# A change to a kernel

A Trainium2 kernel in raw Bass for eight cores. Each change is traced through the code before it is run; then its result is given, and at the end why.

## The inputs

From the reference program:

~~~python
D_MODEL = 2048
BATCH = 1
SEQ = 256
DEPTH = 1
D_MIX = D_MODEL
D_CONV = D_MIX // 2
CONV_GROUPS = 16
CONV_WIDTH = 3
D_MLSTM = D_MIX - D_CONV
MLSTM_HEADS = 4
MLSTM_HEAD_DIM = D_MLSTM // MLSTM_HEADS
MLSTM_CHUNK = 64
N_KEYS = 128
N_EXPERTS = N_KEYS * N_KEYS
PEER_HEADS = 8
PEER_TOPK = 16
D_KEY = 256
PEER_BLOCK = 128
EPS = 1e-6
D_IN_PROJ = 3 * D_CONV + 4 * D_MLSTM + 2 * MLSTM_HEADS
kernel_name = "hymba_conv_mlstm_peer_layer"
_drawn_inputs = setup_inputs
def setup_inputs(seed: int = 0) -> dict:
    key = jax.random.key(seed)
    ks = jax.random.split(key, 16)
    f32 = jnp.float32
    nrm = lambda k, shape, s: jax.random.normal(k, shape, f32) * s
    x = jax.random.normal(ks[0], (BATCH, SEQ, D_MODEL), f32)
    norm_mix_g = 1.0 + nrm(ks[1], (DEPTH, D_MODEL), 0.02)
    w_in = nrm(ks[2], (DEPTH, D_MODEL, D_IN_PROJ), D_MODEL ** -0.5)
    b_igate = nrm(ks[3], (DEPTH, MLSTM_HEADS), 0.1)
    b_fgate = jnp.linspace(3.0, 6.0, MLSTM_HEADS, dtype=f32)[None, :] + nrm(ks[4], (DEPTH, MLSTM_HEADS), 0.1)
    conv_w = nrm(ks[5], (DEPTH, CONV_WIDTH, D_CONV), CONV_WIDTH ** -0.5)
    mlstm_norm_g = 1.0 + nrm(ks[6], (DEPTH, D_MLSTM), 0.02)
    w_out = nrm(ks[7], (DEPTH, D_MIX, D_MODEL), D_MIX ** -0.5)
    norm_ffn_g = 1.0 + nrm(ks[8], (DEPTH, D_MODEL), 0.02)
    w_query = nrm(ks[9], (DEPTH, D_MODEL, PEER_HEADS * D_KEY), D_MODEL ** -0.5)
    sub_keys_1 = nrm(ks[10], (DEPTH, N_KEYS, D_KEY // 2), (D_KEY // 2) ** -0.5)
    sub_keys_2 = nrm(ks[11], (DEPTH, N_KEYS, D_KEY // 2), (D_KEY // 2) ** -0.5)
    expert_u = nrm(ks[12], (DEPTH, N_EXPERTS, D_MODEL), D_MODEL ** -0.5)
    expert_v = nrm(ks[13], (DEPTH, N_EXPERTS, D_MODEL), PEER_HEADS ** -0.5)
    norm_final_g = 1.0 + nrm(ks[14], (D_MODEL,), 0.02)
    return {"x": x, "norm_mix_g": norm_mix_g, "w_in": w_in, "b_igate": b_igate,
            "b_fgate": b_fgate, "conv_w": conv_w, "mlstm_norm_g": mlstm_norm_g,
            "w_out": w_out, "norm_ffn_g": norm_ffn_g, "w_query": w_query,
            "sub_keys_1": sub_keys_1, "sub_keys_2": sub_keys_2, "expert_u": expert_u,
            "expert_v": expert_v, "norm_final_g": norm_final_g}
def setup_inputs(seed=0):
    import zlib
    import numpy as np
    out = dict(_drawn_inputs(seed))
    spreads = {}
    factors = {'b_igate': 200.0, 'mlstm_norm_g': 11.384, 'norm_final_g': 21.516, 'norm_ffn_g': 11.915}
    for name, (base, spread) in spreads.items():
        noise = np.random.default_rng([zlib.crc32(name.encode()), seed]).standard_normal(out[name].shape)
        drawn = base * np.exp(spread * noise) if base else spread * noise
        out[name] = __import__('jax').numpy.asarray(drawn.astype(out[name].dtype))
    for name, factor in factors.items():
        out[name] = (out[name] * factor).astype(out[name].dtype)
    return out
~~~

## The kernel

This version passes the check below. Parts that the changes do not touch are left out, as marked.

~~~python
from contextlib import ExitStack
import concourse.bass as bass
from concourse import mybir
ALU = mybir.AluOpType
ACT = mybir.ActivationFunctionType
AX_X = mybir.AxisListType.X
F32 = mybir.dt.float32
U32 = mybir.dt.uint32
P = 128
CORES = 8
EPS = 1e-6
LOWEST = -3.4028234663852886e38
FAR = 1e30
EXP_FLOOR = -200.0
T, D = 256, 2048
OWN = T // CORES
C = D // P
UC = C // 2
NH, DH = 4, 256
DC, DM = 1024, 1024
NK, DK = 128, 128
PH, TOPK = 8, 16
HALF = TOPK // 2
BLOCK = D // 4
UW = 2048
MATRICES = (("q", 8), ("k", 8), ("cx", 8), ("cc", 8), ("v", 8), ("cb", 8), ("o", 8), ("out", 16),
            ("query0", 8), ("query1", 8))
FIRST = {}
WEIGHT_TILES = 0
# ... lines 30 to 32 left out
SLOTS = 16
SMALL = {}
SMALL_W = 0
# ... lines 36 to 39 left out
def hybrid_layer(nc, x, small, gains, weights, expert_u, expert_v, out):
    with ExitStack() as ctx:
        def sb(name, shape, dt=F32):
            return ctx.enter_context(nc.sbuf_tensor(name, shape, dt))
        def sem(name):
            return ctx.enter_context(nc.semaphore(name))
# ... lines 46 to 50 left out
        G = work[:, 0:D]
        GT = work[:, D:2 * D].rearrange("p (k m) -> p k m", m=P)
# ... lines 53 to 60 left out
        same_token, iota16 = part("same_token"), place[:, 0:TOPK]
# ... lines 62 to 66 left out
        Z, E, LF, F_SUM, A, ONES, VALID = (rows[:, i, :] for i in range(7))
        SEEN_BIAS = rows[:, 3, :]
# ... lines 69 to 72 left out
        mixT = sb("mixT", [P, C, OWN])
        x1, xn2, u_nat = G[:, 0:BLOCK], G[:, BLOCK:2 * BLOCK], G[:, 3 * BLOCK:4 * BLOCK]
        xn2T = G[:, 2 * BLOCK:3 * BLOCK].rearrange("p (c m) -> p c m", m=P)
        mixer = work[:, D:2 * D].rearrange("p (i n) -> p i n", n=T)
# ... lines 77 to 82 left out
        X_SQ, X_MS, X_ROOT, X_INV, X_TMP = (col(2 * i, 2) for i in range(5))
        M_MAX, F_OWN, M_T, LIMIT, NQ, DEN = (col(10 + i) for i in range(6))
        SQ, MS, ROOT, INV, TMP, WARM, EPS_COL = (col(16 + i) for i in range(7))
        area = x_nat[:, :, :].rearrange("p a d -> p (a d)")
        taken = [0]
        def after_window(words):
            taken[0] += words
            assert taken[0] <= 2 * D
            return area[:, taken[0] - words:taken[0]]
# ... lines 92 to 98 left out
        idx_f = after_window(TOPK)
        gate, dots, acts = pairs(TOPK), pairs(TOPK), pairs(TOPK)
        total = after_window(2)
        spread = after_window(2 * TOPK * OWN).rearrange("p (g k t) -> p g k t", g=2, t=OWN)
        idx, v_idx = sb("idx", [P, 2, TOPK], U32), sb("v_idx", [P, 2, TOPK], U32)
        unused = after_window(TOPK)
        products = [xnT[:, i * UC:(i + 1) * UC, :].rearrange("p k t -> p (k t)") for i in range(2)]
        ps = ctx.enter_context(nc.psum_tensor("ps", [P, 8, 512], F32))
        flat = ps[:, :, :].rearrange("p b n -> p (b n)")
        chunks = flat.rearrange("p (k t) -> p k t", t=T)
        x_rep = flat[:, 0:D]
        gathered = [sem(f"gathered{s}") for s in range(SLOTS)]
        landed = [sem(f"landed{s}") for s in range(SLOTS)]
        x_landed = [sem(f"x_landed{a}") for a in range(2)]
        small_landed, gains_landed, out_stored = sem("small_landed"), sem("gains_landed"), sem("out_stored")
        constants, own_taken, own_copied = sem("constants"), sem("own_taken"), sem("own_copied")
        gains_spread, gains_copied = sem("gains_spread"), sem("gains_copied")
        tile_used, dotted, summed = sem("tile_used"), sem("dotted"), sem("summed")
        dve_step, warm = sem("dve_step"), sem("warm")
        x_squared, x_mean, x_root, x_inv, xs_dve, xs_act = (
            sem("x_squared"), sem("x_mean"), sem("x_root"), sem("x_inv"), sem("xs_dve"), sem("xs_act"))
        x_turned, xnT_dve, xnT_act = sem("x_turned"), sem("xnT_dve"), sem("xnT_act")
        gate_w_ready, gates_done, gate_act, gate_dve = (
            sem("gate_w_ready"), sem("gates_done"), sem("gate_act"), sem("gate_dve"))
        q_copied, q_turned, qT_ready = sem("q_copied"), sem("q_turned"), sem("qT_ready")
        G_copied, G_turned, GT_ready, S_done, sw_ready, sw_turned, swT_ready = (
            sem("G_copied"), sem("G_turned"), sem("GT_ready"), sem("S_done"), sem("sw_ready"),
            sem("sw_turned"), sem("swT_ready"))
        sx_done, sxT_ready, h_ready, h_squared, h_mean, h_root = (
            sem("sx_done"), sem("sxT_ready"), sem("h_ready"), sem("h_squared"), sem("h_mean"),
            sem("h_root"))
        cx_copied, u_ready, u_turned, uT_ready = (
            sem("cx_copied"), sem("u_ready"), sem("u_turned"), sem("uT_ready"))
        cb_copied, cb_turned, conv_ready = (
            sem("cb_copied"), sem("cb_turned"), sem("conv_ready"))
        o_ready, ml_ready, ml_turned, mix_ready = (
            sem("o_ready"), sem("ml_ready"), sem("ml_turned"), sem("mix_ready"))
        x1_ready, squared, sum_done, root_done, xn2_ready, xn2_turned, xn2T_ready, rep_done = (
            sem("x1_ready"), sem("squared"), sem("sum_done"), sem("root_done"),
            sem("xn2_ready"), sem("xn2_turned"), sem("xn2T_ready"), sem("rep_done"))
        s_done, s_copied, soft_in, soft_out, idx_ready, acts_ready, v_idx_ready, spread_ready = (
            sem("s_done"), sem("s_copied"), sem("soft_in"), sem("soft_out"), sem("idx_ready"), sem("acts_ready"),
            sem("v_idx_ready"), sem("spread_ready"))
        out_ready = sem("out_ready")
        def slot(n):
            return n % SLOTS
        def wait_landed(eng, n):
            if n < WEIGHT_TILES:
                eng.wait_ge(landed[slot(n)], 16 * (n // SLOTS + 1))
            else:
                eng.wait_ge(gathered[slot(n)], 16 * ((n - WEIGHT_TILES) // SLOTS + 1))
        def u_tile(g, k):
            return WEIGHT_TILES + TOPK * g + k
        def v_tile(g, k):
            return u_tile(g, k) + 2 * TOPK
        def last_of(name):
            return FIRST[name] + dict(MATRICES)[name]
        def free_slot(eng, n):
            before = n - SLOTS
            if before < 0:
                return
            if before < WEIGHT_TILES:
                eng.wait_ge(tile_used, before + 1)
                return
            m = before - WEIGHT_TILES
            if m < 2 * TOPK:
                eng.wait_ge(dotted, m + 1)
            else:
                eng.wait_ge(summed, m - 2 * TOPK + 1)
        with nc.Block() as block:
            @block.sync
            def _(sp):
                for a in range(2):
                    sp.dma_start(x_nat[:, a, :], x[a * P:(a + 1) * P, :]).then_inc(x_landed[a], 16)
                for n in range(WEIGHT_TILES):
                    free_slot(sp, n)
                    sp.dma_start(ring[:, slot(n), :], weights[n]).then_inc(landed[slot(n)], 16)
                sp.wait_ge(out_ready, 1)
                sp.dma_start(out, x1).then_inc(out_stored, 16)
                sp.wait_ge(out_stored, 16)
            @block.gpsimd
            def _(pool):
                pool.memset(ident, 0.0).then_inc(constants, 1)
                pool.iota(place[:, :], [[1, T]], base=0, channel_multiplier=0,
                          allow_small_or_imprecise_dtypes=True).then_inc(constants, 1)
                pool.wait_ge(constants, 2)
                pool.affine_select(out=ident, in_=ident, compare_op=ALU.not_equal, fill=1.0, base=0,
                                   pattern=[[-1, P]], channel_multiplier=1).then_inc(constants, 1)
                pool.wait_ge(small_landed, 16)
                for g in range(2):
                    src = part("gate_w").rearrange("p (k n) -> p k n", k=C)[:, :, g * NH:(g + 1) * NH]
                    nc.gpsimd.tensor_copy(gate_w[:, g, :, :].rearrange("p k (h t) -> p k h t", h=NH),
                                          src.unsqueeze(3).broadcast_to([P, C, NH, OWN])).then_inc(gate_w_ready, 1)
                for g in range(2):
                    for k in range(TOPK):
                        if k % HALF == 0:
                            pool.wait_ge(idx_ready, 2 * g + k // HALF + 1)
                        n = u_tile(g, k)
                        free_slot(pool, n)
                        pool.indirect_dma_start(
                            ring[:, slot(n), :], None, expert_u,
                            bass.IndirectOffsetOnAxis(ap=idx[:, g, k:k + 1], axis=0))\
                            .then_inc(gathered[slot(n)], 16)
                for g in range(2):
                    pool.wait_ge(v_idx_ready, g + 1)
                    for k in range(TOPK):
                        n = v_tile(g, k)
                        free_slot(pool, n)
                        pool.indirect_dma_start(
                            ring[:, slot(n), :], None, expert_v,
                            bass.IndirectOffsetOnAxis(ap=v_idx[:, g, k:k + 1], axis=0),
                            bounds_check=NK * NK - 1, oob_is_err=False).then_inc(gathered[slot(n)], 16)
            @block.tensor
            def _(pe):
                def weight_tile(n):
                    wait_landed(pe, n)
                    return ring[:, slot(n), :]
                def project(name, lhs, groups, bank):
                    rows_of, width = P // groups, 1024 // groups
                    for i in range(8):
                        w = weight_tile(FIRST[name] + i)
                        for kk in range(2):
                            k = 2 * i + kk
                            for g in range(groups):
                                last = nc.tensor.matmul(
                                    ps[g * rows_of:(g + 1) * rows_of, bank, 0:width], lhs(k, g),
                                    w[:, kk * 1024 + g * width:kk * 1024 + (g + 1) * width],
                                    start=k == 0, stop=k == C - 1)
                        last.then_inc(tile_used, 1)
                own = lambda k, g: xnT[:, k, T - OWN:T]
                own_and_before = lambda k, g: xnT[:, k, T - 64:T]
                pe.wait_ge(constants, 3)
                pe.wait_ge(x_landed[1], 16)
                for b in range(4):
                    last = nc.tensor.matmul(ps[b * OWN:(b + 1) * OWN, 7, :], ident[:, P - OWN:P],
                                            x_nat[:, 1, b * BLOCK:(b + 1) * BLOCK], start=True, stop=True)
                last.then_inc(own_taken, 1)
                pe.wait_ge(xs_dve, 1)
                pe.wait_ge(xs_act, 1)
                pe.wait_ge(own_copied, 1)
                for k in range(C):
                    for a in range(2):
                        last = nc.tensor.transpose(chunks[:, k, a * P:(a + 1) * P], x_nat[:, a, k * P:(k + 1) * P], ident)
                    if k % 2 == 1:
                        last.then_inc(x_turned, 1)
                pe.wait_ge(gate_w_ready, 2)
                for g in range(2):
                    for k in range(C):
                        if g == 0 and k % 2 == 0:
                            pe.wait_ge((xnT_dve, xnT_act)[k // 2 % 2], k // 4 * 2 + 2)
                        last = nc.tensor.matmul(ps[:, 0, g * T:(g + 1) * T], gate_w[:, g, k, :], xnT[:, k, :],
                                                start=k == 0, stop=k == C - 1)
                    last.then_inc(gates_done, 1)
                pe.wait_ge(gains_landed, 16)
                for i in range(2):
                    last = nc.tensor.matmul(ps[:, 2 + i, :], gain_rows[:, 2 * BLOCK:], gain_rows[:, i * BLOCK:(i + 1) * BLOCK],
                                            start=True, stop=True)
                last.then_inc(gains_spread, 1)
                project("q", own, NH, 1)
                pe.wait_ge(q_copied, 1)
                for c in range(2):
                    last = nc.tensor.transpose(ps[:, 1, T + c * P:T + (c + 1) * P], q_sb[:, c * P:(c + 1) * P], ident)
                last.then_inc(q_turned, 1)
                def turn_G(j):
                    pe.wait_ge(G_copied, j + 1)
                    if j >= 2:
                        pe.wait_ge(GT_ready, j - 1)
                    for c in range(4):
                        last = nc.tensor.transpose(ps[:, 2 + j % 2, c * P:(c + 1) * P],
                                                   G[:, j * BLOCK + c * P:j * BLOCK + (c + 1) * P], ident)
                    last.then_inc(G_turned, 1)
                pe.wait_ge(qT_ready, 1)
                pe.wait_ge(gains_copied, 2)
                for j in range(4):
                    for c in range(2):
                        w = weight_tile(FIRST["k"] + 2 * j + c)
                        for h in range(NH):
                            last = nc.tensor.matmul(ps[h * OWN:(h + 1) * OWN, 4 + j, :],
                                                    qT[:, c, h * OWN:(h + 1) * OWN],
                                                    w[:, h * BLOCK:(h + 1) * BLOCK], start=c == 0, stop=c == 1)
# ... lines 279 to 282 left out
                for k in range(C):
                    if k % 4 == 0:
                        pe.wait_ge(GT_ready, k // 4 + 1)
                    last = nc.tensor.matmul(ps[:, 1, 0:T], GT[:, k, :], xnT[:, k, :], start=k == 0, stop=k == C - 1)
                last.then_inc(S_done, 1)
                project("cx", own_and_before, 2, 2)
                project("cc", own_and_before, 2, 3)
                pe.wait_ge(sw_ready, 1)
                for a in range(2):
                    last = nc.tensor.transpose(ps[:, 1, T + a * P:T + (a + 1) * P], sw[:, a * P:(a + 1) * P], ident)
                last.then_inc(sw_turned, 1)
                pe.wait_ge(swT_ready, 1)
                for k in range(C):
                    for a in range(2):
                        last = nc.tensor.matmul(ps[:, 4 + k // 4, k % 4 * P:(k % 4 + 1) * P],
                                                x_nat[:, a, k * P:(k + 1) * P], swT[:, a, :],
                                                start=a == 0, stop=a == 1)
                    if k % 4 == 3:
                        last.then_inc(sx_done, 1)
                pe.wait_ge(u_ready, 1)
                for c in range(4):
                    last = nc.tensor.transpose(ps[:, 2, c * P:(c + 1) * P], u_nat[:, c * P:(c + 1) * P], ident)
                last.then_inc(u_turned, 1)
                pe.wait_ge(sxT_ready, 4)
                project("v", lambda k, h: sxT[:, k, h * OWN:(h + 1) * OWN], NH, 0)
                project("cb", own, NH, 1)
                project("o", own, NH, 3)
                pe.wait_ge(cb_copied, 1)
                for c in range(2):
                    last = nc.tensor.transpose(ps[:, 1, T + c * P:T + (c + 1) * P], cb_sb[:, c * P:(c + 1) * P], ident)
                last.then_inc(cb_turned, 1)
                pe.wait_ge(conv_ready, 1)
                for k in range(C):
                    if k == C // 2:
                        pe.wait_ge(ml_ready, 1)
                        for c in range(2):
                            last = nc.tensor.transpose(ps[:, 3, T + c * P:T + (c + 1) * P],
                                                       sig_o[:, c * P:(c + 1) * P], ident)
                        last.then_inc(ml_turned, 1)
                        pe.wait_ge(mix_ready, 1)
                    w = weight_tile(FIRST["out"] + k)
                    for b in range(4):
                        last = nc.tensor.matmul(ps[b * OWN:(b + 1) * OWN, 4, :], mixT[:, k, :],
                                                w[:, b * BLOCK:(b + 1) * BLOCK], start=k == 0, stop=k == C - 1)
                    last.then_inc(tile_used, 1)
                def sum_blocks(r):
                    pe.wait_ge(squared, r + 1)
                    nc.tensor.matmul(ps[:, 5, 0:1], same_token, SQ, start=True, stop=True).then_inc(sum_done, 1)
                sum_blocks(0)
                pe.wait_ge(xn2_ready, 1)
                for c in range(4):
                    last = nc.tensor.transpose(ps[:, 6, c * P:(c + 1) * P], xn2[:, c * P:(c + 1) * P], ident)
                last.then_inc(xn2_turned, 1)
                for b in range(4):
                    last = nc.tensor.matmul(ps[:, b, :], same_token[b * OWN:(b + 1) * OWN, :],
                                            xn2[b * OWN:(b + 1) * OWN, :], start=True, stop=True)
                last.then_inc(rep_done, 1)
                pe.wait_ge(xn2T_ready, 1)
                for g in range(2):
                    project(f"query{g}", lambda k, h: xn2T[:, k % 4, k // 4 * OWN:(k // 4 + 1) * OWN], NH, 4 + g)
                    pe.wait_ge(q_copied, g + 2)
                    for c in range(2):
                        last = nc.tensor.transpose(ps[:, 4 + g, T + c * P:T + (c + 1) * P],
                                                   q_sb[:, c * P:(c + 1) * P], ident)
                    last.then_inc(q_turned, 1)
                    pe.wait_ge(qT_ready, g + 2)
                    for s in range(2):
                        last = nc.tensor.matmul(ps[:, 7 - g, s * NK:(s + 1) * NK], qT[:, s, :], keys[:, s, :],
                                                start=True, stop=True)
                    last.then_inc(s_done, 1)
                nc.tensor.matmul(ps[:, 4, :], ident, x1, start=True, stop=False, skip_group_check=True)
                for g in range(2):
                    pe.wait_ge(spread_ready, g + 1)
                    for k in range(TOPK):
                        v = weight_tile(v_tile(g, k))
                        for b in range(4):
                            last = nc.tensor.matmul(ps[b * OWN:(b + 1) * OWN, 4, :], spread[:, g, k, :],
                                                    v[:, b * BLOCK:(b + 1) * BLOCK], start=False,
                                                    stop=g == 1 and k == TOPK - 1, skip_group_check=True)
                        last.then_inc(summed, 1)
                sum_blocks(1)
            @block.scalar
            def _(act):
                act.dma_start(smalls[:, :], small).then_inc(small_landed, 16)
                act.dma_start(gain_rows, gains).then_inc(gains_landed, 16)
                act.wait_ge(warm, 1)
                nc.scalar.activation(WARM, WARM, ACT.Sqrt).then_inc(warm, 1)
                for a in range(2):
                    act.wait_ge(x_landed[a], 16)
                    nc.scalar.activation(xnT[:, a * UC:(a + 1) * UC, :].rearrange("p k t -> p (k t)"), x_nat[:, a, :], ACT.Square,
                                         accum_out=X_SQ[:, a:a + 1]).then_inc(x_squared, 1)
                act.wait_ge(x_mean, 1)
                nc.scalar.activation(X_ROOT, X_MS, ACT.Sqrt).then_inc(x_root, 1)
                act.wait_ge(x_inv, 1)
                act.wait_ge(own_taken, 1)
                nc.scalar.activation(x_nat[:, 1, :], x_nat[:, 1, :], ACT.Copy, scale=X_INV[:, 1:2]).then_inc(xs_act, 1)
                act.wait_ge(small_landed, 16)
                for k in range(C):
                    if k // 2 % 2 == 1:
                        act.wait_ge(x_turned, k // 2 + 1)
                        nc.scalar.activation(xnT[:, k, :], chunks[:, k, :], ACT.Copy, scale=g_mix[:, k:k + 1])\
                            .then_inc(xnT_act, 1)
                act.wait_ge(gate_dve, 1)
                nc.scalar.activation(E, E, ACT.Exp, scale=-1.0).then_inc(gate_act, 1)
                act.wait_ge(gate_dve, 2)
                nc.scalar.activation(E, E, ACT.Ln).then_inc(gate_act, 1)
                act.wait_ge(gate_dve, 3)
                nc.scalar.activation(LIMIT, M_T, ACT.Exp, scale=-1.0).then_inc(gate_act, 1)
                nc.scalar.activation(E, A, ACT.Exp).then_inc(gate_act, 1)
                act.wait_ge(gains_spread, 1)
# ... lines 393 to 396 left out
                for j in range(4):
                    act.wait_ge(tile_used, FIRST["k"] + 2 * (j + 1))
                    nc.scalar.activation(G[:, j * BLOCK:(j + 1) * BLOCK], ps[:, 4 + j, :], ACT.Copy, scale=DH ** -0.5)\
                        .then_inc(G_copied, 1)
                act.wait_ge(sw_turned, 1)
# ... lines 402 to 404 left out
                nc.scalar.activation(u_nat, ps[:, 2, :], ACT.Copy).then_inc(cx_copied, 1)
                act.wait_ge(u_turned, 1)
                nc.scalar.activation(uT[:, :, :].rearrange("p (b c) t -> p c b t", b=2),
                                     ps[:, 2, :].rearrange("p (c b t) -> p c b t", c=4, b=2), ACT.Copy)\
                    .then_inc(uT_ready, 1)
                act.wait_ge(h_ready, 1)
                nc.scalar.activation(q_sb[:, :], h_sb, ACT.Square, accum_out=SQ).then_inc(h_squared, 1)
                act.wait_ge(h_mean, 1)
                nc.scalar.activation(ROOT, MS, ACT.Sqrt).then_inc(h_root, 1)
                act.wait_ge(tile_used, last_of("cb"))
                nc.scalar.activation(cb_sb, ps[:, 1, 0:T], ACT.Copy).then_inc(cb_copied, 1)
                act.wait_ge(tile_used, last_of("o"))
                nc.scalar.activation(sig_o, ps[:, 3, 0:DH], ACT.Sigmoid).then_inc(o_ready, 1)
                act.wait_ge(o_ready, 1)
                nc.scalar.activation(WARM, WARM, ACT.Sqrt)
                def root_of_mean(r):
                    act.wait_ge(sum_done, r + 1)
                    nc.scalar.activation(ROOT, ps[:, 5, 0:1], ACT.Sqrt, scale=1.0 / D, bias=EPS_COL).then_inc(root_done, 1)
                act.wait_ge(x1_ready, 1)
                nc.scalar.activation(xn2, x1, ACT.Square, accum_out=SQ).then_inc(squared, 1)
                root_of_mean(0)
                for g in range(2):
                    act.wait_ge(tile_used, last_of(f"query{g}"))
                    nc.scalar.activation(q_sb[:, :], ps[:, 4 + g, 0:T], ACT.Copy).then_inc(q_copied, 1)
                    act.wait_ge(s_done, g + 1)
                    nc.scalar.activation(scores[:, :, :].rearrange("p s n -> p (s n)"), ps[:, 7 - g, 0:2 * NK], ACT.Copy)\
                        .then_inc(s_copied, 1)
                    act.wait_ge(soft_in, g + 1)
                    nc.scalar.activation(gate[:, g, :], gate[:, g, :], ACT.Exp).then_inc(soft_out, 1)
                for g in range(2):
                    act.wait_ge(dotted, TOPK * (g + 1))
                    nc.scalar.activation(acts[:, g, :], dots[:, g, :], ACT.Gelu).then_inc(acts_ready, 1)
                nc.scalar.activation(WARM, WARM, ACT.Sqrt)
                act.wait_ge(summed, 2 * TOPK)
                nc.scalar.activation(xn2, ps[:, 4, :], ACT.Square, accum_out=SQ).then_inc(squared, 1)
                root_of_mean(1)
            @block.vector
            def _(dve):
                steps = [0]
                def chain(ins):
                    steps[0] += 1
                    ins.then_inc(dve_step, 1)
                    dve.wait_ge(dve_step, steps[0])
                def inverse_root(ms, root, inv, tmp):
                    chain(nc.vector.reciprocal(inv, root))
                    chain(nc.vector.scalar_tensor_tensor(out=tmp, in0=inv, scalar=-0.5, in1=inv, op0=ALU.mult, op1=ALU.mult))
                    chain(nc.vector.tensor_tensor(tmp, tmp, ms, ALU.mult))
                    chain(nc.vector.scalar_tensor_tensor(out=inv, in0=tmp, scalar=1.5, in1=inv, op0=ALU.add, op1=ALU.mult))
                nc.vector.memset(WARM, 1.0).then_inc(warm, 1)
                nc.vector.memset(EPS_COL, EPS)
                chain(nc.vector.memset(ONES, 1.0))
                dve.wait_ge(own_taken, 1)
                nc.vector.tensor_copy(x_own[:, :], ps[:, 7, :]).then_inc(own_copied, 1)
                dve.wait_ge(x_squared, 2)
                nc.vector.tensor_scalar(X_MS, X_SQ, 1.0 / D, EPS, ALU.mult, ALU.add).then_inc(x_mean, 1)
                dve.wait_ge(x_mean, 1)
                dve.wait_ge(x_root, 1)
# ... lines 462 to 475 left out
                dve.wait_ge(gates_done, 2)
                chain(nc.vector.tensor_scalar(Z, ps[:, 0, T:2 * T], part("b_f"), None, ALU.add))
                nc.vector.scalar_tensor_tensor(out=E, in0=Z, scalar=-1.0, in1=Z, op0=ALU.mult, op1=ALU.max)\
                    .then_inc(gate_dve, 1)
                chain(nc.vector.scalar_tensor_tensor(out=A, in0=ps[:, 0, 0:T], scalar=part("b_i"), in1=SEEN_BIAS,
                                                     op0=ALU.add, op1=ALU.add))
                dve.wait_ge(gate_act, 1)
                nc.vector.tensor_scalar(E, E, 1.0, None, ALU.add).then_inc(gate_dve, 1)
                dve.wait_ge(gate_act, 2)
                chain(nc.vector.scalar_tensor_tensor(out=LF, in0=Z, scalar=0.0, in1=E, op0=ALU.min, op1=ALU.subtract))
                chain(nc.vector.tensor_tensor(LF, LF, VALID, ALU.mult))
                chain(nc.vector.tensor_tensor_scan(F_SUM, ONES, LF, 0.0, ALU.mult, ALU.add))
                chain(nc.vector.tensor_tensor(A, A, F_SUM, ALU.subtract))
                chain(nc.vector.tensor_reduce(M_MAX, A, AX_X, ALU.max))
                chain(nc.vector.tensor_scalar(M_MAX, M_MAX, 0.0, None, ALU.max))
                chain(nc.vector.tensor_tensor(Z[:, 0:OWN], F_SUM[:, T - OWN:T], same_token[:, 0:OWN], ALU.mult))
                chain(nc.vector.tensor_reduce(F_OWN, Z[:, 0:OWN], AX_X, ALU.add))
                chain(nc.vector.tensor_tensor(M_T, F_OWN, M_MAX, ALU.add))
                nc.vector.tensor_scalar(A, A, M_MAX, EXP_FLOOR, ALU.subtract, ALU.max).then_inc(gate_dve, 1)
                dve.wait_ge(q_turned, 1)
# ... lines 496 to 503 left out
                dve.wait_ge(sw_ready, 1)
                chain(nc.vector.tensor_reduce(NQ, sw[:, :], AX_X, ALU.add))
                chain(nc.vector.scalar_tensor_tensor(out=DEN, in0=NQ, scalar=-1.0, in1=NQ, op0=ALU.mult, op1=ALU.max))
                chain(nc.vector.tensor_tensor(DEN, DEN, LIMIT, ALU.max))
# ... lines 508 to 516 left out
                def tap(w, dst):
                    return nc.vector.tensor_tensor(dst, uT[:, :, 30 + w:30 + w + OWN],
                                                   taps[:, w, :].unsqueeze(2).broadcast_to([P, 8, OWN]), ALU.mult)
                dve.wait_ge(uT_ready, 1)
                chain(tap(0, conv_y))
                for w in (1, 2):
                    chain(tap(w, conv_t))
                    chain(nc.vector.tensor_tensor(conv_y, conv_y, conv_t, ALU.add))
                dve.wait_ge(tile_used, last_of("v"))
                nc.vector.tensor_scalar(h_sb, ps[:, 0, 0:DH], DEN, None, ALU.mult).then_inc(h_ready, 1)
                dve.wait_ge(h_squared, 1)
                nc.vector.tensor_scalar(MS, SQ, 1.0 / DH, EPS, ALU.mult, ALU.add).then_inc(h_mean, 1)
                dve.wait_ge(h_mean, 1)
                dve.wait_ge(h_root, 1)
                inverse_root(MS, ROOT, INV, TMP)
                dve.wait_ge(cb_turned, 1)
                nc.vector.tensor_tensor(mixT[:, 0:8, :].rearrange("p (g c) t -> p g c t", c=2),
                                        ps[:, 1, T:2 * T].rearrange("p (c g t) -> p g c t", c=2, g=NH),
                                        conv_y.rearrange("p (g c) t -> p g c t", c=2), ALU.mult)\
                    .then_inc(conv_ready, 1)
                dve.wait_ge(o_ready, 1)
                nc.vector.scalar_tensor_tensor(out=sig_o, in0=h_sb, scalar=INV, in1=sig_o,
                                               op0=ALU.mult, op1=ALU.mult).then_inc(ml_ready, 1)
                dve.wait_ge(ml_turned, 1)
                nc.vector.tensor_tensor(mixT[:, 8:16, :].rearrange("p (h c) t -> p c h t", c=2),
                                        ps[:, 3, T:2 * T].rearrange("p (c h t) -> p c h t", c=2, h=NH),
                                        g_ml.unsqueeze(3).broadcast_to([P, 2, NH, OWN]), ALU.mult).then_inc(mix_ready, 1)
                def inverse_root_of_mean(r):
                    dve.wait_ge(root_done, r + 1)
                    chain(nc.vector.tensor_scalar(MS, ps[:, 5, 0:1], 1.0 / D, EPS, ALU.mult, ALU.add))
                    chain(nc.vector.reciprocal(INV, ROOT))
                    chain(nc.vector.scalar_tensor_tensor(out=TMP, in0=INV, scalar=MS, in1=INV, op0=ALU.mult, op1=ALU.mult))
                    chain(nc.vector.tensor_scalar(TMP, TMP, -0.5, 1.5, ALU.mult, ALU.add))
                dve.wait_ge(tile_used, last_of("out"))
                nc.vector.tensor_tensor(x1, ps[:, 4, :], x_own[:, :], ALU.add).then_inc(x1_ready, 1)
                dve.wait_ge(squared, 1)
                dve.wait_ge(gains_copied, 2)
                chain(nc.vector.tensor_tensor(xn2, x1, g_ffn[:, :], ALU.mult))
                inverse_root_of_mean(0)
                nc.vector.tensor_scalar(xn2, xn2, INV, TMP, ALU.mult, ALU.mult).then_inc(xn2_ready, 1)
                dve.wait_ge(xn2_turned, 1)
                nc.vector.tensor_copy(xn2T[:, :, :].rearrange("p c m -> p (c m)"), ps[:, 6, :]).then_inc(xn2T_ready, 1)
                def top8(groups):
                    for src, values, places, _ in groups:
                        last = nc.vector.max(values[:, 0:HALF], src)
                    chain(last)
                    for src, values, places, _ in groups:
                        last = nc.vector.max_index(places[:, 0:HALF], values[:, 0:HALF], src)
                    return last
                def next8(groups):
                    for src, values, _, spare in groups:
                        last = nc.vector.match_replace(spare, values[:, 0:HALF], src, LOWEST)
                    chain(last)
                    for _, values, _, spare in groups:
                        last = nc.vector.max(values[:, HALF:], spare)
                    chain(last)
                    for _, values, places, spare in groups:
                        last = nc.vector.max_index(places[:, HALF:], values[:, HALF:], spare)
                    return last
                def experts_of(g, i):
                    ks = slice(i * HALF, (i + 1) * HALF)
                    spots = [P, 2, HALF, TOPK]
                    nc.vector.tensor_scalar(half_i[:, 0, ks], best_i[:, ks], 4, None, ALU.logical_shift_right)
# ... lines 580 to 583 left out
                    chain(nc.vector.tensor_tensor(match[:, :, ks, :], match[:, :, ks, :],
                                                  top_f.unsqueeze(2).broadcast_to(spots), ALU.mult))
                    chain(nc.vector.tensor_reduce(found[:, :, ks], match[:, :, ks, :], AX_X, ALU.add))
                    chain(nc.vector.scalar_tensor_tensor(out=idx_f[:, ks], in0=found[:, 0, ks], scalar=float(NK),
                                                         in1=found[:, 1, ks], op0=ALU.mult, op1=ALU.add))
                    nc.vector.tensor_copy(idx[:, g, ks], idx_f[:, ks]).then_inc(idx_ready, 1)
                def query_turned(g):
                    dve.wait_ge(q_turned, g + 2)
                    nc.vector.tensor_copy(qT[:, :, :].rearrange("p c m -> p (c m)"), ps[:, 4 + g, T:2 * T])\
                        .then_inc(qT_ready, 1)
                def choose(g):
# ... lines 595 to 598 left out
                    chain(nc.vector.tensor_tensor(cand.rearrange("p (a b) -> p a b", b=TOPK),
                                                  top_v[:, 0, :].unsqueeze(2).broadcast_to([P, TOPK, TOPK]),
                                                  top_v[:, 1, :].unsqueeze(1).broadcast_to([P, TOPK, TOPK]), ALU.add))
                    nc.vector.tensor_copy(top_f, top_i)
                    by_pair = [(cand, best_v, best_i, left[:, 0, :])]
# ... lines 604 to 609 left out
                    dve.wait_ge(soft_out, g + 1)
                    chain(nc.vector.tensor_reduce(total[:, g:g + 1], gate[:, g, :], AX_X, ALU.add))
                    chain(nc.vector.reciprocal(total[:, g:g + 1], total[:, g:g + 1]))
                    chain(nc.vector.tensor_scalar(gate[:, g, :], gate[:, g, :], total[:, g:g + 1], None, ALU.mult))
                def dot(g, k):
                    n = u_tile(g, k)
                    done = TOPK * g + k
                    if done >= 2:
                        dve.wait_ge(dotted, done - 1)
                    wait_landed(dve, n)
                    u = ring[:, slot(n), :]
                    nc.vector.scalar_tensor_tensor(out=products[k % 2], in0=u, scalar=1.0, in1=x_rep, op0=ALU.mult, op1=ALU.mult,
                                                   accum_out=dots[:, g, k:k + 1]).then_inc(dotted, 1)
                def weigh(g):
                    dve.wait_ge(acts_ready, g + 1)
                    chain(nc.vector.tensor_tensor(acts[:, g, :], acts[:, g, :], gate[:, g, :], ALU.mult))
                    chain(nc.vector.tensor_scalar(unused, acts[:, g, :], 0.0, float(NK * NK), ALU.is_equal, ALU.mult))
                    nc.vector.tensor_tensor(v_idx[:, g, :], unused, idx[:, g, :], ALU.add).then_inc(v_idx_ready, 1)
                    nc.vector.tensor_tensor(spread[:, g, :, :], acts[:, g, :].unsqueeze(2).broadcast_to([P, TOPK, OWN]),
                                            same_token[:, 0:OWN].unsqueeze(1).broadcast_to([P, TOPK, OWN]), ALU.mult)\
                        .then_inc(spread_ready, 1)
                query_turned(0)
                choose(0)
                query_turned(1)
                choose(1)
                dve.wait_ge(rep_done, 1)
                for g in range(2):
                    for k in range(TOPK):
                        dot(g, k)
                    weigh(g)
                dve.wait_ge(squared, 2)
                chain(nc.vector.tensor_tensor(x1, ps[:, 4, :], g_final[:, :], ALU.mult))
                inverse_root_of_mean(1)
                nc.vector.tensor_scalar(x1, x1, INV, TMP, ALU.mult, ALU.mult).then_inc(out_ready, 1)
def build_program():
    nc = bass.Bass("TRN2", target_bir_lowering=False)
    dram = lambda name, shape, kind="ExternalInput": nc.dram_tensor(name, shape, F32, kind=kind).ap()
    hybrid_layer(nc, dram("x_window", (T, D)), dram("small", (P, SMALL_W)), dram("gains", (4, 2 * BLOCK + P)),
                 dram("weights", (WEIGHT_TILES, P, UW)), dram("expert_u", (NK * NK, D)), dram("expert_v", (NK * NK, D)),
                 dram("out", (P, BLOCK), "ExternalOutput"))
    return nc
def kernel(x, norm_mix_g, w_in, b_igate, b_fgate, conv_w, mlstm_norm_g, w_out, norm_ffn_g, w_query, sub_keys_1,
           sub_keys_2, expert_u, expert_v, norm_final_g):
    import numpy as np
    from concourse.bass_utils import run_bass_kernel_spmd
    arr = lambda a: np.asarray(a)
    x, w_in, w_out, w_query = arr(x)[0], arr(w_in)[0], arr(w_out)[0], arr(w_query)[0]
    def two_chunks(w):
        return w.reshape(8, 2, P, 1024).transpose(0, 2, 1, 3).reshape(8, P, UW)
# ... lines 659 to 668 left out
    shared = {
        "g_mix": chunk_cols(arr(norm_mix_g)[0]),
        "gate_w": w_in[:, -2 * NH:].reshape(C, P, 2 * NH).transpose(1, 0, 2).reshape(P, -1),
        "b_i": by_head(arr(b_igate)[0]), "b_f": by_head(arr(b_fgate)[0]),
        "same_token": (token[:, None] == token[None, :]).astype(np.float32),
        "taps": arr(conv_w)[0].reshape(3, DC // P, P).transpose(2, 0, 1).reshape(P, -1),
        "g_ml": arr(mlstm_norm_g)[0].reshape(NH, 2, P).transpose(2, 1, 0).reshape(P, -1),
# ... lines 676 to 692 left out
~~~

## The check

Each version is built for the chip and then run in the instruction-level simulator with its race detector on. The run must end, and the outputs must be finite and agree with the reference within bounds. A version can fail by a data race, a semaphore race, a deadlock, NaN or inf, wrong values, a read of memory that it has not written, or a refusal by the build. The simulator fills memory that was never written with NaN and refuses most reads of bytes that still belong to an earlier tile.

## Change 1, to the kernel above

~~~diff
--- before.py
+++ after.py
@@ -111,6 +111,7 @@
         landed = [sem(f"landed{s}") for s in range(SLOTS)]
         x_landed = [sem(f"x_landed{a}") for a in range(2)]
         small_landed, gains_landed, out_stored = sem("small_landed"), sem("gains_landed"), sem("out_stored")
+        rest_stored = sem("rest_stored")
         constants, own_taken, own_copied = sem("constants"), sem("own_taken"), sem("own_copied")
         gains_spread, gains_copied = sem("gains_spread"), sem("gains_copied")
         tile_used, dotted, summed = sem("tile_used"), sem("dotted"), sem("summed")
@@ -139,7 +140,8 @@
         s_done, s_copied, soft_in, soft_out, idx_ready, acts_ready, v_idx_ready, spread_ready = (
             sem("s_done"), sem("s_copied"), sem("soft_in"), sem("soft_out"), sem("idx_ready"), sem("acts_ready"),
             sem("v_idx_ready"), sem("spread_ready"))
-        out_ready = sem("out_ready")
+        y_sum_done, y_root_done, out_ready = (
+            sem("y_sum_done"), sem("y_root_done"), sem("out_ready"))
         def slot(n):
             return n % SLOTS
         def wait_landed(eng, n):
@@ -174,8 +176,9 @@
                     free_slot(sp, n)
                     sp.dma_start(ring[:, slot(n), :], weights[n]).then_inc(landed[slot(n)], 16)
                 sp.wait_ge(out_ready, 1)
-                sp.dma_start(out, x1).then_inc(out_stored, 16)
+                sp.dma_start(out[:, 0:T], x1[:, 0:T]).then_inc(out_stored, 16)
                 sp.wait_ge(out_stored, 16)
+                sp.wait_ge(rest_stored, 16)
             @block.gpsimd
             def _(pool):
                 pool.memset(ident, 0.0).then_inc(constants, 1)
@@ -325,10 +328,9 @@
                         last = nc.tensor.matmul(ps[b * OWN:(b + 1) * OWN, 4, :], mixT[:, k, :],
                                                 w[:, b * BLOCK:(b + 1) * BLOCK], start=k == 0, stop=k == C - 1)
                     last.then_inc(tile_used, 1)
-                def sum_blocks(r):
-                    pe.wait_ge(squared, r + 1)
-                    nc.tensor.matmul(ps[:, 5, 0:1], same_token, SQ, start=True, stop=True).then_inc(sum_done, 1)
-                sum_blocks(0)
+                pe.wait_ge(squared, 1)
+                for bank in (5, 7):
+                    nc.tensor.matmul(ps[:, bank, 0:1], same_token, SQ, start=True, stop=True).then_inc(sum_done, 1)
                 pe.wait_ge(xn2_ready, 1)
                 for c in range(4):
                     last = nc.tensor.transpose(ps[:, 6, c * P:(c + 1) * P], xn2[:, c * P:(c + 1) * P], ident)
@@ -360,7 +362,9 @@
                                                     v[:, b * BLOCK:(b + 1) * BLOCK], start=False,
                                                     stop=g == 1 and k == TOPK - 1, skip_group_check=True)
                         last.then_inc(summed, 1)
-                sum_blocks(1)
+                pe.wait_ge(squared, 2)
+                for bank in (5, 7):
+                    nc.tensor.matmul(ps[:, bank, 0:1], same_token, SQ, start=True, stop=True).then_inc(y_sum_done, 1)
             @block.scalar
             def _(act):
                 act.dma_start(smalls[:, :], small).then_inc(small_landed, 16)
@@ -417,12 +421,10 @@
                 nc.scalar.activation(sig_o, ps[:, 3, 0:DH], ACT.Sigmoid).then_inc(o_ready, 1)
                 act.wait_ge(o_ready, 1)
                 nc.scalar.activation(WARM, WARM, ACT.Sqrt)
-                def root_of_mean(r):
-                    act.wait_ge(sum_done, r + 1)
-                    nc.scalar.activation(ROOT, ps[:, 5, 0:1], ACT.Sqrt, scale=1.0 / D, bias=EPS_COL).then_inc(root_done, 1)
                 act.wait_ge(x1_ready, 1)
                 nc.scalar.activation(xn2, x1, ACT.Square, accum_out=SQ).then_inc(squared, 1)
-                root_of_mean(0)
+                act.wait_ge(sum_done, 1)
+                nc.scalar.activation(ROOT, ps[:, 5, 0:1], ACT.Sqrt, scale=1.0 / D, bias=EPS_COL).then_inc(root_done, 1)
                 for g in range(2):
                     act.wait_ge(tile_used, last_of(f"query{g}"))
                     nc.scalar.activation(q_sb[:, :], ps[:, 4 + g, 0:T], ACT.Copy).then_inc(q_copied, 1)
@@ -437,7 +439,10 @@
                 nc.scalar.activation(WARM, WARM, ACT.Sqrt)
                 act.wait_ge(summed, 2 * TOPK)
                 nc.scalar.activation(xn2, ps[:, 4, :], ACT.Square, accum_out=SQ).then_inc(squared, 1)
-                root_of_mean(1)
+                act.wait_ge(y_sum_done, 1)
+                nc.scalar.activation(ROOT, ps[:, 5, 0:1], ACT.Sqrt, scale=1.0 / D, bias=EPS_COL).then_inc(y_root_done, 1)
+                act.wait_ge(out_ready, 2)
+                act.dma_start(out[:, T:], x1[:, T:]).then_inc(rest_stored, 16)
             @block.vector
             def _(dve):
                 steps = [0]
@@ -541,9 +546,10 @@
                 nc.vector.tensor_tensor(mixT[:, 8:16, :].rearrange("p (h c) t -> p c h t", c=2),
                                         ps[:, 3, T:2 * T].rearrange("p (c h t) -> p c h t", c=2, h=NH),
                                         g_ml.unsqueeze(3).broadcast_to([P, 2, NH, OWN]), ALU.mult).then_inc(mix_ready, 1)
-                def inverse_root_of_mean(r):
-                    dve.wait_ge(root_done, r + 1)
-                    chain(nc.vector.tensor_scalar(MS, ps[:, 5, 0:1], 1.0 / D, EPS, ALU.mult, ALU.add))
+                def inverse_root_of_mean(summed_up, rooted):
+                    dve.wait_ge(summed_up, 2)
+                    chain(nc.vector.tensor_scalar(MS, ps[:, 7, 0:1], 1.0 / D, EPS, ALU.mult, ALU.add))
+                    dve.wait_ge(rooted, 1)
                     chain(nc.vector.reciprocal(INV, ROOT))
                     chain(nc.vector.scalar_tensor_tensor(out=TMP, in0=INV, scalar=MS, in1=INV, op0=ALU.mult, op1=ALU.mult))
                     chain(nc.vector.tensor_scalar(TMP, TMP, -0.5, 1.5, ALU.mult, ALU.add))
@@ -552,7 +558,7 @@
                 dve.wait_ge(squared, 1)
                 dve.wait_ge(gains_copied, 2)
                 chain(nc.vector.tensor_tensor(xn2, x1, g_ffn[:, :], ALU.mult))
-                inverse_root_of_mean(0)
+                inverse_root_of_mean(sum_done, root_done)
                 nc.vector.tensor_scalar(xn2, xn2, INV, TMP, ALU.mult, ALU.mult).then_inc(xn2_ready, 1)
                 dve.wait_ge(xn2_turned, 1)
                 nc.vector.tensor_copy(xn2T[:, :, :].rearrange("p c m -> p (c m)"), ps[:, 6, :]).then_inc(xn2T_ready, 1)
@@ -639,8 +645,9 @@
                     weigh(g)
                 dve.wait_ge(squared, 2)
                 chain(nc.vector.tensor_tensor(x1, ps[:, 4, :], g_final[:, :], ALU.mult))
-                inverse_root_of_mean(1)
-                nc.vector.tensor_scalar(x1, x1, INV, TMP, ALU.mult, ALU.mult).then_inc(out_ready, 1)
+                inverse_root_of_mean(y_sum_done, y_root_done)
+                for half in (slice(0, T), slice(T, 2 * T)):
+                    nc.vector.tensor_scalar(x1[:, half], x1[:, half], INV, TMP, ALU.mult, ALU.mult).then_inc(out_ready, 1)
 def build_program():
     nc = bass.Bass("TRN2", target_bir_lowering=False)
     dram = lambda name, shape, kind="ExternalInput": nc.dram_tensor(name, shape, F32, kind=kind).ap()
~~~

### Trace

**1. The diff, hunk by hunk.**
- Semaphores: `rest_stored`, `y_sum_done` and `y_root_done` are added.
- SP: the store covers `out[:, 0:T]` from `x1[:, 0:T]`; a wait on `rest_stored` is added.
- PE, first norm: `sum_blocks(0)` becomes two matmuls into column 0 of banks 5 and 7, each incrementing `sum_done`.
- PE, last norm: the same two banks, with `y_sum_done`.
- ACT: `root_of_mean` is inlined. Bank 5 is read after count 1, and `root_done` or `y_root_done` is raised. At the end, ACT issues the store of columns T onward after `out_ready` 2.
- DVE: `inverse_root_of_mean(summed_up, rooted)` reads bank 7 after count 2, then waits for the root. The final scaling becomes two instructions of 256 columns.

**2. Names and space.** Do `sum_blocks`, `root_of_mean` or the old one-argument call survive? The printed call sites are all replaced, and the omitted DVE lines before the definition could not call a local name not yet bound. The printed semaphores come to about 107, the three new ones included, against the 256 on the core that the Trainium skill's overview gives, of which some are reserved. No buffer is added.

**3. First norm, bank 7 before the write.** Who last used bank 7? `own_taken` placed x there, and PE waits for `own_copied`. The transposes then put chunks 14 and 15 there, and projection "k" wrote it with j=3, which ACT copied into `G`. The `sx` matmuls for k=12..15 wrote it last. Is their evacuation finished before the sum? PE executes `pe.wait_ge(sxT_ready, 4)` before projecting "v", matching four banks of four chunks each. The copying lines are left out, but bank 5 belongs to the same group of four and was already rewritten after this wait. The projections v, cb, o and out use banks 0, 1, 3 and 4, so nothing printed touches bank 7 in between.

**4. First norm, the counts.** ACT's Square raises `squared` to 1, with `SQ` complete. PE passes `pe.wait_ge(squared, 1)`; the bank 5 matmul raises `sum_done` to 1 and the bank 7 matmul raises it to 2. The Trainium skill's TensorE page says MATMULs start and complete in program order, so value 1 means bank 5 is written and value 2 means both are.

Can ACT read while PE is writing? ACT reads bank 5 after value 1, while PE may be writing bank 7. These are different banks. DVE reads bank 7 only after value 2, possibly alongside ACT's read of bank 5. Again the banks differ, so no collision follows.

**5. First norm, moving the root wait.** The old helper waited for the root before writing `MS`; the new one writes `MS` first. Could ACT still be using `MS`? Its printed reader is `nc.scalar.activation(ROOT, MS, ACT.Sqrt).then_inc(h_root, 1)`, and DVE waited on `h_root` earlier. The norm's new activation reads PSUM and `EPS_COL`, not `MS`. `ROOT` is read by `reciprocal` only after `dve.wait_ge(rooted, 1)`, and the chain covers `MS`, `INV` and `TMP`. The early `MS` write is safe.

**6. Reuse of banks 5 and 7 by the queries.** For g=0, the scores go to bank 7 (`7 - g`), columns 0 to 255, which include the sum's column. Is DVE's read of that column finished? `xn2_ready` is raised after the chained `MS` and after the wait for `ROOT`; PE waits for it, then for `xn2T_ready`, before the queries. This also closes ACT's read of bank 5 before query1 writes there at `4 + g` = 5.

**7. PSUM accumulation bits.** The new matmuls have `start=True`, which clears bits over the whole 2 KiB bank in the written quadrants. At the first use, the bank 4 output group has already stopped. At the second, bank 4's group has stopped with the last v tile. Banks 5 and 7 hold no open group at either point, so no partial sum is lost.

**8. Last norm, before the writes.** `dotted` reaches 32, `weigh` raises `spread_ready` to 2, and PE finishes `summed` at 32. ACT squares bank 4 and raises `squared` to 2. Could the copy of scores out of bank 7 still be active? That copy precedes the final Square on ACT, whose queue the skill calls strict FIFO. ACT also waits for `soft_in` after each scores copy, DVE for `soft_out`, and PE for `spread_ready`. Bank 5's readers are ACT's `q_copied` copy and DVE's `qT_ready` copy; PE waits on both. The omitted part of `choose` need not be guessed at.

**9. Last norm, the reads.** The counts repeat on fresh semaphores: `y_sum_done` goes 1 then 2, and `y_root_done` reaches 1. Had `sum_done` been shared, the threshold of 2 would already have been met; separate names exclude that. Meanwhile DVE multiplies bank 4 into `x1` after `squared` 2, so ACT has left bank 4 and PE writes only 5 and 7. The second writes of `SQ` and `ROOT` come after the first readers: PE's two `SQ` matmuls precede the v sums, and DVE's `ROOT` use precedes `spread_ready`.

**10. The split output.** `x1` is 512 columns. The halves are 0..255 and 256..511, raising `out_ready` to 1 and 2 from the in-order DVE queue. Does SP's store overlap the second scaling? SP reads columns 0..255 while DVE writes 256..511; the bytes differ. ACT waits for 2 before storing the upper half. Both scalings follow the chained write of `TMP` and of all of `x1`. The two DRAM destinations are disjoint and cover 512 columns.

**11. Completion and cycles.** Each store has its own completion semaphore, raised by 16, and SP waits for both at 16. ACT's last wait needs DVE's scaling, which needs `y_root_done`, raised earlier on ACT. PE's sums need `squared` 2, also raised earlier on ACT. No cycle appears. An ACT DMA is HWDGE, plain and without a cast, which is legal.

**12. Weighing.** The arithmetic is unchanged: both banks receive the same sum from the same operands. The riskiest new access is the sum in column 0 of bank 7, which query0's scores overwrite; `pe.wait_ge(xn2_ready, 1)` closes it. The remaining uncertainty lies in omitted evacuation lines. The forecast is a pass.

Verdict before the run: it passes the check (chance of passing: 94 in 100).

### Result

The version passed the check. It also gave the right result on a Trainium2 chip.

## Why change 1 passed

A near version failed with a data race:

~~~text
PsumBankConflict: PSUM bank conflict (core 0): DVE READ(ps) and the earlier Activation READ(ps) both use PSUM bank 5, partitions 0-31, and nothing orders them: the earlier instruction is Activation instruction #36 and engine DVE is only synchronized with Activation instructions through #35.
Prior Instruction I-1529 : ACT Activation out=[dt.float32@stat_set+18:[[32, 128], [1, 1]]] in=[dt.float32@ps_set+2560:[[4096, 128], [1, 1]], dt.float32@stat_set+22:[[32, 128], [1, 1]], 0.00048828125, 0] func=ActivationFunctionType.Sqrt  update:S[root_done]++1
[cut]
~~~

From that version to this one:

~~~diff
--- before.py
+++ after.py
@@ -330,5 +330,6 @@
                     last.then_inc(tile_used, 1)
                 pe.wait_ge(squared, 1)
-                nc.tensor.matmul(ps[:, 5, 0:1], same_token, SQ, start=True, stop=True).then_inc(sum_done, 1)
+                for bank in (5, 7):
+                    nc.tensor.matmul(ps[:, bank, 0:1], same_token, SQ, start=True, stop=True).then_inc(sum_done, 1)
                 pe.wait_ge(xn2_ready, 1)
                 for c in range(4):
@@ -363,5 +364,6 @@
                         last.then_inc(summed, 1)
                 pe.wait_ge(squared, 2)
-                nc.tensor.matmul(ps[:, 5, 0:1], same_token, SQ, start=True, stop=True).then_inc(y_sum_done, 1)
+                for bank in (5, 7):
+                    nc.tensor.matmul(ps[:, bank, 0:1], same_token, SQ, start=True, stop=True).then_inc(y_sum_done, 1)
             @block.scalar
             def _(act):
@@ -546,6 +548,6 @@
                                         g_ml.unsqueeze(3).broadcast_to([P, 2, NH, OWN]), ALU.mult).then_inc(mix_ready, 1)
                 def inverse_root_of_mean(summed_up, rooted):
-                    dve.wait_ge(summed_up, 1)
-                    chain(nc.vector.tensor_scalar(MS, ps[:, 5, 0:1], 1.0 / D, EPS, ALU.mult, ALU.add))
+                    dve.wait_ge(summed_up, 2)
+                    chain(nc.vector.tensor_scalar(MS, ps[:, 7, 0:1], 1.0 / D, EPS, ALU.mult, ALU.add))
                     dve.wait_ge(rooted, 1)
                     chain(nc.vector.reciprocal(INV, ROOT))
~~~

The easiest place to break is the moved root wait. The old helper ran `dve.wait_ge(root_done, r + 1)` before DVE read `ps[:, 5, 0:1]`, so ACT's Sqrt had already left bank 5. The new helper writes `MS` first and calls `dve.wait_ge(rooted, 1)` afterwards, so DVE and ACT may read their sums together.

They hold two banks apart: PE writes the sum under `for bank in (5, 7):`, ACT reads bank 5 after count 1, and DVE reads `ps[:, 7, 0:1]` after `dve.wait_ge(summed_up, 2)`. Because of counts 1 and 2, neither read meets these PE writes in its own bank.

The near version wrote one matmul and let DVE read bank 5 after count 1. The message reports that bank on partitions 0-31, DVE READ against the Activation READ that updates `root_done`. The cut text does not name the DVE instruction; the `MS` `tensor_scalar` is the only read of `ps` in the helper, and it comes before the wait on `rooted`. Offset 2560 is 5 × 512, the start of bank 5.

The rule, from the message and from the PSUM page, is that two reads by different engines conflict on one bank and quadrant. The page has measured such read pairs raising `PSUM_COLLISION`. The near version on a chip: not run. The same split guards the last norm, whose near form was not reached by the message.

The trace in hindsight. Step 4 decided it: it noted that DVE's read could run beside ACT's read of bank 5 and closed the case with the two banks, which is what the near version lacks. Step 5 found the moved wait itself, but tested it only for `MS` and `ROOT`. Step 12 named bank 7's reuse by query0 as the riskiest access, a place that the near message does not concern.

Recounted: 107 semaphores, bank 7 as chunks 14 and 15, and halves 0..255 and 256..511 all stand.

Step 3 rested on left-out evacuation lines behind `sxT_ready`; step 8 argued from printed lines and set the left-out part of `choose` aside. The simulator pass reports no race there; the chip result shows right values in the run made.

To carry over. When a wait on another engine's PSUM read is moved below one's own read, check whether both reads use the same bank and quadrant, since two reads also conflict; separate banks need a count that covers the later write.
